# A change to a kernel

A Trainium2 kernel in raw Bass. Each change is traced through the code before it is run; then its result is given, and at the end why.

## The inputs

From the reference program:

~~~python
D_MODEL = 1024
BATCH = 1
SEQ = 1024
DEPTH = 1
DEC_BATCH = 8
DEC_SEQ = 8
PAST_LEN = 2048
PAGE_SIZE = 128
H_ATT = 8
HEAD_DIM = 64
ATT_W = H_ATT * HEAD_DIM
IDX_HEADS = 4
IDX_DIM = 64
TOPK_MAX = 256
Q_BLOCK = 128
H_RET = 8
RET_DK = 64
RET_DV = 64
RET_W = H_RET * RET_DV
RET_CHUNK = 128
ROPE_BASE = 10000.0
NUM_BUCKETS = 32
MAX_DISTANCE = 1024
N_GROUPS = 4
EXPERTS_PER_GROUP = 8
N_EXPERTS = N_GROUPS * EXPERTS_PER_GROUP
TOP_EXPERTS = 2
D_EXPERT = 256
NORM_EPS = 1e-6
GN_EPS = 1e-5
IN_SIZES = (ATT_W, ATT_W, ATT_W, IDX_HEADS * IDX_DIM, IDX_DIM, IDX_HEADS,
            H_RET * RET_DK, H_RET * RET_DK, RET_W, RET_W)
N_IN = sum(IN_SIZES)
kernel_name = "hybrid_dsa_retention_hmoe_step"
_drawn_inputs = setup_inputs
def setup_inputs(seed: int = 0) -> dict:
    key = jax.random.key(seed)
    ks = jax.random.split(key, 24)
    n_pages = PAST_LEN // PAGE_SIZE
    n_phys = (DEC_BATCH * n_pages * 5) // 4
    def nrm(k, shape, s=1.0):
        return s * jax.random.normal(k, shape, jnp.float32)
    perm = jax.random.permutation(ks[6], n_phys)
    page_table = perm[: DEC_BATCH * n_pages].reshape(DEC_BATCH, n_pages).astype(jnp.int32)
    return {
        "x_prompt": nrm(ks[0], (BATCH, SEQ, D_MODEL)),
        "x_sample": nrm(ks[1], (DEC_BATCH, DEC_SEQ, D_MODEL)),
        "cache_k": nrm(ks[2], (DEPTH, n_phys, PAGE_SIZE, H_ATT, HEAD_DIM)),
        "cache_v": nrm(ks[3], (DEPTH, n_phys, PAGE_SIZE, H_ATT, HEAD_DIM)),
        "cache_kidx": nrm(ks[4], (DEPTH, n_phys, PAGE_SIZE, IDX_DIM)),
        "state_ret": nrm(ks[5], (DEPTH, DEC_BATCH, H_RET, RET_DK, RET_DV), 0.5),
        "page_table": page_table,
        "rel_bias": nrm(ks[7], (NUM_BUCKETS, H_ATT), 0.5),
        "ln1_g": 1.0 + nrm(ks[8], (DEPTH, D_MODEL), 0.02),
        "w_in": nrm(ks[9], (DEPTH, D_MODEL, N_IN), D_MODEL ** -0.5),
        "q_norm_g": 1.0 + nrm(ks[10], (DEPTH, HEAD_DIM), 0.02),
        "k_norm_g": 1.0 + nrm(ks[11], (DEPTH, HEAD_DIM), 0.02),
        "ret_gn_g": 1.0 + nrm(ks[12], (DEPTH, RET_W), 0.02),
        "ret_gn_b": nrm(ks[13], (DEPTH, RET_W), 0.02),
        "w_out": nrm(ks[14], (DEPTH, ATT_W + RET_W, D_MODEL), (ATT_W + RET_W) ** -0.5),
        "ln2_g": 1.0 + nrm(ks[15], (DEPTH, D_MODEL), 0.02),
        "w_group": nrm(ks[16], (DEPTH, D_MODEL, N_GROUPS), D_MODEL ** -0.5),
        "w_expert": nrm(ks[17], (DEPTH, D_MODEL, N_EXPERTS), D_MODEL ** -0.5),
        "w_gate": nrm(ks[18], (DEPTH, N_EXPERTS, D_MODEL, D_EXPERT), D_MODEL ** -0.5),
        "w_up": nrm(ks[19], (DEPTH, N_EXPERTS, D_MODEL, D_EXPERT), D_MODEL ** -0.5),
        "w_down": nrm(ks[20], (DEPTH, N_EXPERTS, D_EXPERT, D_MODEL), D_EXPERT ** -0.5),
    }
def setup_inputs(seed=0):
    import zlib
    import numpy as np
    out = dict(_drawn_inputs(seed))
    spreads = {}
    factors = {'q_norm_g': 7.645, 'k_norm_g': 2.755, 'ret_gn_g': 3.246, 'ret_gn_b': 2.744, 'ln2_g': 2.864}
    for name, (base, spread) in spreads.items():
        noise = np.random.default_rng([zlib.crc32(name.encode()), seed]).standard_normal(out[name].shape)
        drawn = base * np.exp(spread * noise) if base else spread * noise
        out[name] = __import__('jax').numpy.asarray(drawn.astype(out[name].dtype))
    for name, factor in factors.items():
        out[name] = (out[name] * factor).astype(out[name].dtype)
    return out
~~~

## The kernel

This version passes the check below. Parts that the changes do not touch are left out, as marked.

~~~python
from contextlib import ExitStack
import numpy as np
import concourse.bass as bass
from concourse import mybir
ALU = mybir.AluOpType
ACT = mybir.ActivationFunctionType
F32 = mybir.dt.float32
BF16 = mybir.dt.bfloat16
U32 = mybir.dt.uint32
I32 = mybir.dt.int32
AX_X = mybir.AxisListType.X
P = 128
D = 1024
KD = D // P
SEQ = 1024
# ... lines 16 to 18 left out
NT = SEQ // P
TILES = NT + 1
# ... lines 21 to 45 left out
def rows_of(i):
    return P if i < NT else NS
def cols_of(i):
    return slice(i * P, i * P + rows_of(i))
def column_groups(i, n):
    if i < NT:
# ... lines 52 to 70 left out
def first_norm_and_index(nc, S, A, g_dram, identity_dram, w, w_dram, z, nat, rows_out, tables, casts, weights):
    share = -(-len(tables) // (TILES - 2))
    with ExitStack() as ctx:
        sb = lambda n, s, d=F32: ctx.enter_context(nc.sbuf_tensor("n1_" + n, s, d))
        sem = stage_semaphores(nc, ctx, "n1_")
# ... lines 76 to 96 left out
        def _(sp):
            for i in range(TILES):
                if i >= 3:
                    sp.wait_ge(xn_ready, i - 2)
                sp.dma_start(x[:rows_of(i), i % 3, :], S["x_rows"](i)).then_inc(x_loaded[i % 3], 16)
# ... lines 102 to 112 left out
        def _(act):
            act.dma_start(w, w_dram).then_inc(w_loaded, 16)
            def norm(i):
                n = rows_of(i)
# ... lines 117 to 122 left out
            def take(i):
                n = rows_of(i)
# ... lines 125 to 130 left out
            def take_turned(i):
                act.wait_ge(i_turned, i + 1)
                nc.scalar.activation(A["qiT"][:, :, cols_of(i)], psT[i % 2][:, 0:2, :rows_of(i)], ACT.Copy)
                nc.scalar.activation(A["kiT"][:, cols_of(i)], psT[i % 2][:, 2, :rows_of(i)], ACT.Copy).then_inc(i_taken, 1)
# ... lines 135 to 142 left out
        def _(dve):
            link = Chain(dve, dve_done)
            dve.wait_ge(g_loaded, 16)
            def norm(i):
                n = rows_of(i)
# ... lines 148 to 154 left out
            def take_turned(i):
                n = rows_of(i)
# ... lines 157 to 159 left out
            def spread(i):
                n = rows_of(i)
# ... lines 162 to 181 left out
        def _(pe):
            def turn(i):
                n = rows_of(i)
# ... lines 185 to 203 left out
            def turn_back(i):
                n = rows_of(i)
# ... lines 206 to 219 left out
        def _(pool):
            for i in range(TILES):
                pool.wait_ge(nat_ready, i + 1)
                pool.dma_start(rows_out(i), nat[:rows_of(i), i % 2, 256:320]).then_inc(stored[i % 2], 16)
            pool.wait_ge(stored[0], 16 * ((TILES + 1) // 2))
            pool.wait_ge(stored[1], 16 * (TILES // 2))
def gate_and_scores(nc, S, A, X, w, w_gate_loaded, skewed):
    FIRST = PAST + DS - SEQ
    blocks = list(range(TOPK // P, NT))
# ... lines 229 to 236 left out
    order = []
    given = [0]
    def gate_steps(n):
        for g in range(given[0], min(given[0] + n, KD * len(gate_units))):
            order.append(("gate", g))
        given[0] = min(given[0] + n, KD * len(gate_units))
    gate_steps(KD)
    for q in range(len(bias_parts)):
        order.append(("bias", q))
        gate_steps(1)
    for p in range(8):
        order.append(("pair", p))
        gate_steps(1)
        order.append(("keys", p))
        gate_steps(1)
    for m in range(KP):
        order.append(("heads", m))
        gate_steps(1)
        order.append(("pair", 8 + m))
        gate_steps(1)
        if m:
            order.append(("sum", m - 1))
    order.append(("sum", KP - 1))
    for p in range(13, len(pairs)):
        order.append(("pair", p))
        gate_steps(2)
        order.append(("keys", p - 5))
        gate_steps(2)
    order.append(("keys", 15))
    gate_steps(3)
    for m in range(KP, 2 * KP):
        order.append(("heads", m))
        gate_steps(3)
        if m > KP:
            order.append(("sum", m - 1))
    gate_steps(KD * len(gate_units))
    order.append(("sum", 2 * KP - 1))
    with ExitStack() as ctx:
        sb = lambda n, s, d=F32: ctx.enter_context(nc.sbuf_tensor("x_" + n, s, d))
        sem = stage_semaphores(nc, ctx, "x_")
# ... lines 277 to 298 left out
        def _(sp):
            sp.dma_start(rb[:, :], S["rel_bias"]).then_inc(b_loaded, 16)
            sp.dma_start(hot, S["c_onehot"]).then_inc(b_loaded, 16)
            with nc.allow_non_contiguous_dma(reason="small pieces of the sample queries"):
# ... lines 303 to 307 left out
                for b in range(DB):
                    for h in range(IH):
                        row = b % 4 * 32 + h * DS
                        sp.dma_start(ws[row:row + DS, b // 4:b // 4 + 1], A["wi"][b * DS:(b + 1) * DS, NT, h:h + 1]
# ... lines 312 to 330 left out
        def _(pe):
# ... lines 332 to 386 left out
            for kind, n in order:
# ... lines 388 to 400 left out
        def _(act):
            def take_gate(q):
                b, t = gate_units[q]
                act.wait_ge(g_ready, q + 1)
                tiles = min(3, NT - t)
                dst = A["mixT"][:, t * D:(t + tiles) * D].rearrange("p (i k t) -> p i k t", i=tiles, k=KD)[:, :, PAIRS + b, :]
                ins = nc.scalar.activation(dst, psG[q % 2][:, :tiles * P].rearrange("p (i t) -> p i t", i=tiles), ACT.Silu)
                if t + 3 > NT:
                    ins = nc.scalar.activation(A["ret"](NT)[:, b, :], psG[q % 2][:, tiles * P:tiles * P + NS], ACT.Silu)
# ... lines 410 to 437 left out
            for kind, n in order:
# ... lines 439 to 449 left out
        def _(dve):
            link = Chain(dve, dve_done)
            link(nc.vector.memset(X["lo"][:, :], 0.0))
            link(nc.vector.memset(X["hi"][:, :], 0.0))
            def weigh_pair(p):
                i, k0, n, h0 = pairs[p]
                acc = X["sc"](i)[:, k0:k0 + n]
                for hh in range(2):
                    u, h = 2 * p + hh, h0 + hh
                    dve.wait_ge(s_taken, u + 1)
                    if h == 0:
                        ins = nc.vector.tensor_scalar(acc, r[:, u % R_BUFS, :n], A["wi"][:, i, h:h + 1], None, ALU.mult)
                    else:
                        ins = nc.vector.scalar_tensor_tensor(acc, r[:, u % R_BUFS, :n], A["wi"][:, i, h:h + 1], acc, ALU.mult, ALU.add)
                    ins.then_inc(r_used, 1)
                    dve.wait_ge(r_used, u + 1)
                if k0 + n == (i + 1) * P and h0 == IH - 2:
                    sc = X["sc"](i)
                    nc.vector.tensor_reduce(X["lo"][:, i:i + 1], sc, AX_X, ALU.min)
                    link(nc.vector.tensor_reduce(X["hi"][:, i:i + 1], sc, AX_X, ALU.max))
                    d = sc[:, i * P:]
                    link(nc.vector.tensor_tensor(d, d, A["causal"][:, :], ALU.add))
            def weigh_heads(m):
                g, part = m // KP, key_parts[m % KP]
                n = 512 if part else NS
                if m == 0:
                    dve.wait_ge(w_loaded, 16 * DB * IH)
                dve.wait_ge(heads_ready, m + 1)
                if m >= 2:
                    dve.wait_ge(row_ready, m - 1)
                nc.vector.tensor_scalar(wsum[:, m % 2, :n], psQ[:, :n], 0.0, ws[:, g:g + 1], ALU.max, ALU.mult).then_inc(heads_weighed, 1)
            for kind, n in order:
                if kind == "pair":
                    weigh_pair(n)
                elif kind == "heads":
                    weigh_heads(n)
# ... lines 486 to 491 stand in the diff
    for q in range(TILES):
        turns_in[3 * q + 1].append(("q", q))
        turns_in[3 * q + 3].append(("k", q))
        turns_in[3 * q + 8].append(("o", q))
    for q in range(TILES):
        turns_in[SECOND + 3 * q + (3 if q < 2 else 2)].append(("qa", q))
        turns_in[SECOND + 3 * q + 3].append(("ka", q))
    turn_no = {t: n for n, t in enumerate(t for some in turns_in for t in some)}
    turned_by = lambda kind, q: turn_no[kind, q] + 1
    halving_in = {3 * p + 2: (2 * p, 2 * p + 1) for p in range(TILES)}
    halving_in.update({SECOND + 2 + n - 2 * TILES: (n,) for n in range(2 * TILES, BISECT)})
    CHOOSE = SECOND + 2 + BISECT - 2 * TILES
    blocks = list(range(TOPK // P, NT))
    with ExitStack() as ctx:
        sb = lambda n, s, d=F32: ctx.enter_context(nc.sbuf_tensor("x2_" + n, s, d))
        sem = stage_semaphores(nc, ctx, "x2_")
        ps = lambda n, s: ctx.enter_context(nc.psum_tensor("x2_" + n, s, F32))
        w, w_loaded = A["w"], A["w_loaded"]
        att_piece = lambda i: A["mixT"][:, i * D:i * D + W]
        ka_piece = lambda i: A["kaF"][:, i * W:(i + 1) * W]
        va_piece = lambda i: A["va"][:, i, :]
        by_pair = lambda piece: piece.rearrange("p (a t) -> p a t", a=PAIRS)
        z = [A["qk_s"][:, :, :, :].rearrange("p c a t -> p (c a t)"), A["va_s"]]
        nat = sb("nat", [P, 2, W])
        vexp = [att_piece(hh) for hh in range(2)]
        on, scaled = att_piece(2), by_pair(att_piece(3))
        qpT, kpT = [by_pair(att_piece(4 + j)) for j in range(2)], [by_pair(att_piece(6 + j)) for j in range(2)]
        s0 = A["kaF"][:, :4 * W].rearrange("p (b a e) -> p b a e", b=DB, a=PAIRS)
        kp_bufs = [ka_piece(4), ka_piece(5), va_piece(3)]
        vr_bufs = [ka_piece(6), ka_piece(7), va_piece(0)]
        kp = lambda q: kp_bufs[q % 2 if q else 2]
        vr = lambda q: vr_bufs[q % 2 if q else 2]
        t = [A["va"][:, 1 + j // 2, j % 2 * 256:j % 2 * 256 + 256].rearrange("p (h r) -> p h r", h=H) for j in range(4)]
        intra = [by_pair(va_piece(4 + hh)) for hh in range(2)]
        o, osq, oT = va_piece(6), va_piece(7), va_piece(7)
        state = sb("state", [P, PAIRS, HD])
        st = sb("st", [P, 4, H])
        ssq, rms, rstd = sb("ssq", [P, 2, H]), sb("rms", [P, 2, H]), sb("rstd", [P, 2, H])
        psZ = [ps(f"psZ{j}", [P, W]) for j in range(2)]
        psT, psI, psO, psU = ps("psT", [P, PAIRS, P]), ps("psI", [P, 2, PAIRS, P]), ps("psO", [P, 2, PAIRS, P]), ps("psU", [P, PAIRS, P])
        z_ready, z_taken = sem("z_ready"), sem("z_taken")
        rotated = [sem("q_rotated"), sem("k_rotated")]
        normed = [sem("q_normed"), sem("k_normed")]
        ssq_ready, head_rooted = [sem("q_ssq_ready"), sem("k_ssq_ready")], [sem("q_rooted"), sem("k_rooted")]
        turned, t_taken, dve_done = sem("turned"), sem("t_taken"), sem("dve_done")
        scores_ready, intra_ready, intra_used = sem("scores_ready"), sem("intra_ready"), sem("intra_used")
        o_ready, oT_ready, oN_ready, o_taken = sem("o_ready"), sem("oT_ready"), sem("oN_ready"), sem("o_taken")
        update_ready, state_ready = sem("update_ready"), sem("state_ready")
        centred, squared, var_ready, rooted, on_ready, ret_ready = (sem("centred"), sem("squared"), sem("var_ready"), sem("rooted"),
                                                                  sem("on_ready"), sem("ret_ready"))
        s0_loaded, v_spread, su_ready, su_taken, s0_stored = sem("s0_loaded"), sem("v_spread"), sem("su_ready"), sem("su_taken"), sem("s0_stored")
        k_stored, v_stored, state_stored = sem("k_stored"), sem("v_stored"), sem("state_stored")
        found, left = sb("found", [P, TILES]), sb("left", [P, TILES])
        act_halve, begin_halving, count_keys, move_bounds, junk = bisection(nc, sb, sem, A, X)
        block = ctx.enter_context(nc.Block())
        @block.sync
        def _(sp):
            sp.dma_start(w[:, 2, :, :], S["w_in"][:, VR:VR + W].rearrange("(k p) n -> p k n", p=P)).then_inc(w_loaded[2], 16)
            for half in range(2):
                for b in range(DB):
                    sp.dma_start(s0[half * HD:(half + 1) * HD, b, :, :],
                                 S["state_ret"][b].rearrange("(pr hh) d e -> hh d pr e", hh=2)[half]).then_inc(s0_loaded, 16)
            sp.wait_ge(su_taken, PAIRS)
            for half in range(2):
                for b in range(DB):
                    sp.dma_start(S["ret_sample"][b].rearrange("(pr hh) d e -> hh d pr e", hh=2)[half],
                                 s0[half * HD:(half + 1) * HD, b, :, :]).then_inc(s0_stored, 16)
            for c, col in enumerate((QA, KA, VA)):
                sp.wait_ge(z_ready, SECOND - 3 + c + 1)
                sp.dma_start(w[:, c, :, :], S["w_in"][:, col:col + W].rearrange("(k p) n -> p k n", p=P)).then_inc(w_loaded[c], 16)
            sp.wait_ge(state_ready, NT)
            for half in range(2):
                sp.dma_start(S["ret_prompt"].rearrange("(pr hh) d e -> hh d pr e", hh=2)[half],
                             state[half * HD:(half + 1) * HD, :, :]).then_inc(state_stored, 16)
            sp.wait_ge(T["skewed"], 16 * 2 * H)
            for h in range(H):
                if h % 4 == 0:
                    sp.wait_ge(z_ready, UNITS - 2 + h // 4)
                src = S["skew"][h].rearrange("p l -> (p l)")
                src = src[P - 1:P - 1 + P * (SEQ + P - 1)].rearrange("(p l) -> p l", l=SEQ + P - 1)[:, :SEQ]
                sp.dma_start(T["bias"][:, h, :], src).then_inc(T["bias_loaded"][h // 2], 16)
            sp.wait_ge(s0_stored, 16 * 2 * DB)
            sp.wait_ge(state_stored, 32)
# ... lines 575 to 581 stand in the diff
                pool.wait_ge(z_taken, SECOND + 3 * a + 3)
                pool.dma_start(S["v_rows"](i), A["va"][:n, i, :]).then_inc(v_stored, 16)
            pool.wait_ge(k_stored, 16 * TILES)
            pool.wait_ge(v_stored, 16 * TILES)
        @block.tensor
# ... lines 587 to 593 stand in the diff
                    pe.wait_ge(z_taken, u - 1)
                for k in range(KD):
                    for rows, of in column_groups(i, W):
                        mm = nc.tensor.matmul(psZ[u % 2][rows, :of.stop - of.start], A["uT"][:, k, cols_of(i)], w[:, c, k, of],
# ... lines 598 to 604 stand in the diff
                elif kind == "k":
                    pe.wait_ge(rotated[1], q + 1)
                    src = kp(q)
                elif kind == "o":
                    pe.wait_ge(on_ready, q + 1)
                    src = on
                else:
                    c = 0 if kind == "qa" else 1
                    pe.wait_ge(normed[c], q + 1)
                    src = nat[:, c, :]
                if turn_no[kind, q]:
                    pe.wait_ge(t_taken, turn_no[kind, q])
                for b in range(PAIRS):
                    mm = nc.tensor.transpose(psT[:, b, :n], src[:n, b * P:(b + 1) * P], A["identity"][:n, :n])
                mm.then_inc(turned, 1)
            def scores(q):
                n = rows_of(order[q])
                pe.wait_ge(t_taken, turned_by("k", q))
                if q:
                    pe.wait_ge(intra_ready, q)
                    pe.wait_ge(o_taken, 1)
                for h in range(H):
                    half = slice(h % 2 * HD, h % 2 * HD + HD)
                    mm = nc.tensor.matmul(psI[:n, h % 2, h // 2, :n], kpT[q % 2][half, h // 2, :n], qpT[q % 2][half, h // 2, :n],
                                          start=True, stop=True)
                mm.then_inc(scores_ready, 1)
            def sample_output():
                pe.wait_ge(intra_ready, 1)
                pe.wait_ge(z_taken, 3)
                pe.wait_ge(s0_loaded, 16 * 2 * DB)
                for h in range(H):
                    mm = nc.tensor.matmul(psO[:HD, h % 2, h // 2, :HD], vr(0)[:NS, h * HD:(h + 1) * HD], intra[h % 2][:NS, h // 2, :NS],
                                          start=(h < 2), stop=False, skip_group_check=True)
                mm.then_inc(intra_used, 1)
                pe.wait_ge(intra_used, 1)
# ... lines 640 to 666 left out
                pe.wait_ge(su_taken, min(q, PAIRS))
                if q > 1:
                    pe.wait_ge(state_ready, q - 1)
                for pr in range(PAIRS):
                    mm = nc.tensor.matmul(psU[:, pr, :], kp(q)[:, pr * P:(pr + 1) * P], vr(q)[:, pr * P:(pr + 1) * P],
                                          start=True, stop=True)
                mm.then_inc(update_ready, 1)
            def sample_update(pr):
                pe.wait_ge(v_spread, 2 * (pr + 1))
                if pr:
                    pe.wait_ge(su_taken, pr)
                    pe.wait_ge(state_ready, pr)
                for hh in range(2):
                    mm = nc.tensor.matmul(psU[hh * HD:(hh + 1) * HD, :, :].rearrange("p a b -> p (a b)"),
                                          kp(0)[:NS, (2 * pr + hh) * HD:(2 * pr + hh + 1) * HD], vexp[hh][:NS, :], start=True, stop=True)
                mm.then_inc(su_ready, 1)
            for u in range(UNITS + 1):
                p, c = divmod(u, 3)
                if u < UNITS:
                    project(u)
                for kind, q in turns_in[u]:
                    turn(kind, q)
                if u == 6:
                    sample_output_back()
                if c == 1 and 1 <= p <= TILES:
                    scores(p - 1)
                if u == 5:
                    sample_output()
                if c == 2 and 2 <= p <= TILES:
                    output(p - 1)
                    update(p - 1)
                if u in (7, 10, 13, 16):
                    sample_update((u - 7) // 3)
        @block.scalar
        def _(act):
# ... lines 702 to 708 stand in the diff
                    if p < TILES:
                        if p >= 3:
                            act.wait_ge(update_ready, p - 2)
                        dst = vr(p)[:n, :]
                    else:
                        dst = A["va"][:n, i, :]
                    for rows, of in column_groups(i, W):
                        ins = nc.scalar.activation(dst[:, of], psZ[u % 2][rows, :of.stop - of.start], ACT.Copy)
                    ins.then_inc(z_taken, 1)
                elif p < TILES:
                    if p:
                        act.wait_ge(rotated[c], p)
                    for rows, of in column_groups(i, W):
                        ins = nc.scalar.activation(z[c][:n, of], psZ[u % 2][rows, :of.stop - of.start], ACT.Copy)
                    ins.then_inc(z_taken, 1)
                else:
                    if q == 0:
                        act.wait_ge(rotated[c], TILES)
                        if c == 0:
                            act.wait_ge(turned, turned_by("q", NT))
                    else:
                        act.wait_ge(normed[c], q)
                        act.wait_ge(turned, turned_by("qa" if c == 0 else "ka", q - 1))
                        if c == 1:
                            act.wait_ge(k_stored, 16 * q)
                    for rows, of in column_groups(i, W):
                        nc.scalar.activation(z[c][:n, of], psZ[u % 2][rows, :of.stop - of.start], ACT.Copy)
# ... lines 736 to 742 stand in the diff
                    if q >= 2:
                        act.wait_ge(o_ready, q - 1)
                    nc.scalar.activation(qpT[q % 2][:, :, :n], psT[:, :, :n], ACT.Copy).then_inc(t_taken, 1)
                elif kind == "k":
                    if q >= 2:
                        act.wait_ge(scores_ready, q - 1)
                    nc.scalar.activation(kpT[q % 2][:, :, :n], psT[:, :, :n], ACT.Copy).then_inc(t_taken, 1)
                elif kind == "o":
                    if q:
                        act.wait_ge(ret_ready, q)
                    for b in range(PAIRS):
                        ins = nc.scalar.activation(scaled[:, b, :n], psT[:, b, :n], ACT.Identity, bias=A["gn_bT"][:, b:b + 1],
                                                   scale=A["gn_gT"][:, b:b + 1])
                    ins.then_inc(t_taken, 1)
# ... lines 757 to 763 stand in the diff
                n = rows_of(order[q])
                if q == 0:
                    act.wait_ge(oN_ready, 1)
                    nc.scalar.activation(o[:n, :], psI[:n, 0, :, :].rearrange("p a t -> p (a t)"), ACT.Copy).then_inc(o_taken, 1)
                else:
                    act.wait_ge(o_ready, q + 1)
                    act.wait_ge(on_ready, q)
                    nc.scalar.activation(o[:, :].rearrange("p (pr hh e) -> p hh pr e", hh=2, e=HD), psO[:, :, :, :HD], ACT.Copy
                                         ).then_inc(o_taken, 1)
            for u in range(UNITS + 1):
                p, c = divmod(u, 3)
                if u < UNITS:
                    take(u)
                for kind, q in turns_in[u]:
                    take_turned(kind, q)
                if u == 5:
                    act.wait_ge(o_ready, 1)
                    nc.scalar.activation(oT[:HD, :].rearrange("p (pr hh e) -> p hh pr e", hh=2, e=HD), psO[:HD, :, :, :HD], ACT.Copy
                                         ).then_inc(oT_ready, 1)
                if u == 6:
                    take_output(0)
                if c == 2 and 2 <= p <= TILES:
                    take_output(p - 1)
                if c == 0 and 0 <= p - 2 < TILES:
                    n = rows_of(order[p - 2])
                    act.wait_ge(centred, p - 1)
                    nc.scalar.activation(osq[:n, :], o[:n, :], ACT.Square).then_inc(squared, 1)
                if c == 1 and 0 <= p - 2 < TILES:
                    n = rows_of(order[p - 2])
# ... lines 793 to 799 stand in the diff
                    act_halve(act, it)
        @block.vector
        def _(dve):
            link = Chain(dve, dve_done)
            link(nc.vector.memset(state[:, :, :], 0.0))
            begin_halving(link)
            def rotate(p, c):
                i = order[p]
                n = rows_of(i)
                r = HD // 2
                dve.wait_ge(z_taken, 3 * p + c + 1)
                if c == 0:
                    if p:
                        dve.wait_ge(turned, turned_by("q", p - 1))
                    out = nat[:n, 0, :]
                else:
                    if p >= 3:
                        dve.wait_ge(update_ready, p - 2)
                    out = kp(p)[:n, :]
                z4 = z[c][:n, :].rearrange("p (h s r) -> p h s r", h=H, s=2)
                o4 = out.rearrange("p (h s r) -> p h s r", h=H, s=2)
                o3 = out.rearrange("p (h e) -> p h e", h=H)
                cos = A["cos"][:n, i, :].unsqueeze(1).to_broadcast([n, H, r])
                sin = A["sin"][:n, i, :].unsqueeze(1).to_broadcast([n, H, r])
                tv = [t[j][:n, :, :] for j in range(4)]
                nc.vector.tensor_tensor(tv[0], z4[:, :, 0, :], cos, ALU.mult)
                nc.vector.tensor_tensor(tv[1], z4[:, :, 1, :], sin, ALU.mult)
                nc.vector.tensor_tensor(tv[2], z4[:, :, 0, :], sin, ALU.mult)
                link(nc.vector.tensor_tensor(tv[3], z4[:, :, 1, :], cos, ALU.mult))
                nc.vector.tensor_tensor(o4[:, :, 0, :], tv[0], tv[1], ALU.subtract)
                link(nc.vector.tensor_tensor(o4[:, :, 1, :], tv[2], tv[3], ALU.add))
                decay = A["decay"][c][:n, 1 if i == NT else 0, :].unsqueeze(2).to_broadcast([n, H, HD])
                nc.vector.tensor_tensor(o3, o3, decay, ALU.mult).then_inc(rotated[c], 1)
            def mask(q):
                i = order[q]
                n = rows_of(i)
# ... lines 836 to 838 left out
                m = A["ret_mask"][:n, 1 if i == NT else 0, :n].unsqueeze(1).to_broadcast([n, PAIRS, n])
# ... lines 840 to 853 left out
                else:
                    dve.wait_ge(su_ready, pr)
                for hh in range(2):
                    h = 2 * pr + hh
                    nc.vector.tensor_tensor(vexp[hh][:NS, :].rearrange("p (b e) -> p b e", b=DB),
                                            A["own_seq"][:NS, :].unsqueeze(2).to_broadcast([NS, DB, HD]),
                                            vr(0)[:NS, h * HD:(h + 1) * HD].unsqueeze(1).to_broadcast([NS, DB, HD]),
                                            ALU.mult).then_inc(v_spread, 1)
            def move_sample_state(pr):
                dve.wait_ge(su_ready, pr + 1)
                link(nc.vector.tensor_tensor(s0[:, :, pr, :], psU[:, :, :].rearrange("p a (b e) -> p (a b) e", e=HD), s0[:, :, pr, :], ALU.add))
                nc.vector.tensor_scalar(s0[:, :, pr, :], s0[:, :, pr, :], A["gamma_chunk"][:, 1, pr:pr + 1], None, ALU.mult).then_inc(su_taken, 1)
            heads = lambda a, n: a[:n, :].rearrange("p (h e) -> p h e", h=H)
            each = lambda a, n: a.unsqueeze(2).to_broadcast([n, H, HD])
            def centre(q):
                n = rows_of(order[q])
                dve.wait_ge(o_taken, q + 1)
                link(nc.vector.tensor_reduce(st[:n, 0, :], heads(o, n), AX_X, ALU.add))
                link(nc.vector.tensor_scalar(st[:n, 0, :], st[:n, 0, :], 1.0 / HD, None, ALU.mult))
                nc.vector.tensor_tensor(heads(o, n), heads(o, n), each(st[:n, 0, :], n), ALU.subtract).then_inc(centred, 1)
            def variance(q):
                n = rows_of(order[q])
                dve.wait_ge(squared, q + 1)
                link(nc.vector.tensor_reduce(st[:n, 3, :], heads(osq, n), AX_X, ALU.add))
                nc.vector.tensor_scalar(st[:n, 1, :], st[:n, 3, :], 1.0 / HD, GN_EPS, ALU.mult, ALU.add).then_inc(var_ready, 1)
            def normalise(q):
                n = rows_of(order[q])
                dve.wait_ge(rooted, q + 1)
                link(nc.vector.reciprocal(st[:n, 3, :], st[:n, 2, :]))
                if q:
                    dve.wait_ge(turned, turned_by("o", q - 1))
                nc.vector.tensor_tensor(heads(on, n), heads(o, n), each(st[:n, 3, :], n), ALU.mult).then_inc(on_ready, 1)
            def finish(q):
                i = order[q]
                n = rows_of(i)
# ... lines 889 to 900 stand in the diff
                ins = nc.vector.tensor_tensor(out, heads(z[c], n), each(rstd[:n, c, :], n), ALU.mult)
                if c == 1:
                    link(ins)
                    ins = nc.vector.tensor_tensor(out, out, A["gk"][:n, :].unsqueeze(1).to_broadcast([n, H, HD]), ALU.mult)
                ins.then_inc(normed[c], 1)
            def choose(i):
                s = X["sc"](i)
                n = s.shape[1]
                above, band, place = junk[:, :n], junk[:, SEQ:SEQ + n], A["va"][:, 6:8, :].rearrange("p i w -> p (i w)")[:, :n]
                link(nc.vector.tensor_scalar(above, s, X["hi"][:, i:i + 1], None, ALU.is_gt, ALU.add, accum_out=found[:, i:i + 1]))
                link(nc.vector.scalar_tensor_tensor(band, s, X["lo"][:, i:i + 1], above, ALU.is_ge, ALU.subtract))
                link(nc.vector.tensor_scalar(left[:, i:i + 1], found[:, i:i + 1], -1.0, float(TOPK), ALU.mult, ALU.add))
                link(nc.vector.tensor_tensor_scan(place, band, band, 0.0, ALU.add, ALU.max))
                link(nc.vector.scalar_tensor_tensor(band, place, left[:, i:i + 1], band, ALU.is_le, ALU.mult))
                link(nc.vector.scalar_tensor_tensor(X["mask"](i), band, -1.0, above, ALU.add, ALU.add))
            def choose_for_sample(step):
                s, lo, hi, c = X["sc_s"][:, :], X["lo"][:NS, NT:], X["hi"][:NS, NT:], slice(NT, NT + 1)
                above, place = junk[:NS, :NK], X["sc_spare"][:NS, :]
                by_row = lambda a: a[:, :PAST].rearrange("q (k r) -> q r k", r=16)
                half = NK // 2
                if step == 0:
                    link(nc.vector.tensor_scalar(above, s, hi, None, ALU.is_gt, ALU.add, accum_out=found[:NS, c]))
                elif step == 1:
                    link(nc.vector.tensor_scalar(left[:NS, c], found[:NS, c], -1.0, float(TOPK), ALU.mult, ALU.add))
                    link(nc.vector.scalar_tensor_tensor(s, s, lo, above, ALU.is_ge, ALU.subtract))
                elif step == 2:
                    link(nc.vector.tensor_tensor_scan(place[:, :half], s[:, :half], s[:, :half], 0.0, ALU.add, ALU.max))
                elif step == 3:
                    link(nc.vector.tensor_tensor_scan(place[:, half:], s[:, half:], s[:, half:], place[:, half - 1:half], ALU.add, ALU.max))
                elif step == 4:
                    link(nc.vector.scalar_tensor_tensor(s, place, left[:NS, c], s, ALU.is_le, ALU.mult))
                elif step == 5:
                    link(nc.vector.scalar_tensor_tensor(X["mask_s"][:, PAST:], s[:, PAST:], -1.0, above[:, PAST:], ALU.add, ALU.add))
                    link(nc.vector.scalar_tensor_tensor(X["mask_s"][:, :PAST].rearrange("q (r k) -> q r k", r=16), by_row(s), -1.0,
                                                        by_row(above), ALU.add, ALU.add))
            for u in range(UNITS + 1):
# ... lines 937 to 942 left out
                    if 1 <= p - 2 < TILES:
                        centre(p - 2)
                    if p < TILES:
                        rotate(p, 0)
                    if p == 2:
                        centre(0)
                    if TILES <= p < 2 * TILES:
                        sum_squares(p - TILES, 0)
                elif c == 1:
                    if 0 <= p - 2 < TILES:
                        variance(p - 2)
                    if p < TILES:
                        rotate(p, 1)
                    if 1 <= p <= TILES:
                        mask(p - 1)
                    if 0 <= p - 2 < TILES:
                        normalise(p - 2)
                    if p >= TILES:
                        scale_heads(p - TILES, 0)
                        sum_squares(p - TILES, 1)
                elif p >= TILES:
                    scale_heads(p - TILES, 1)
                if u == 5:
                    spread_values(0)
                if u in (8, 11, 14, 17):
                    pr = (u - 8) // 3
                    move_sample_state(pr)
                    if pr + 1 < PAIRS:
                        spread_values(pr + 1)
                for it in halving_in.get(u, ()):
                    if it:
                        move_bounds(dve, it - 1)
                    count_keys(dve, it)
                if u == CHOOSE:
                    move_bounds(dve, BISECT - 1)
                if 0 <= u - CHOOSE < len(blocks) - 1:
                    for i in blocks[:2] if u == CHOOSE else blocks[u - CHOOSE + 1:u - CHOOSE + 2]:
                        choose(i)
                if 0 <= u - CHOOSE - len(blocks) + 1:
                    choose_for_sample(u - CHOOSE - len(blocks) + 1)
def bisection(nc, sb, sem, A, X):
    def view(i):
        return X["sc"](i) if i < NT else X["sc_s"][:, :]
    blocks = list(range(TOPK // P, NT))
    on_act = [NT, NT - 1, blocks[1]]
    on_dve = [i for i in blocks if i not in on_act]
    c0 = blocks[0]
    two, mid, nmid, count = sb("two", [P, TILES]), sb("mid", [P, TILES]), sb("nmid", [P, TILES]), sb("count", [P, TILES])
    want, up, down = sb("want", [P, TILES]), sb("up", [P, TILES]), sb("down", [P, TILES])
    junk = sb("junk", [P, sum(view(i).shape[1] for i in on_dve)], BF16)
    junk_at = [sum(view(i).shape[1] for i in on_dve[:j]) for j in range(len(on_dve) + 1)]
    junk_act = X["junk_act"]
    mid_ready, act_counted, dve_counted, dve_step = sem("mid_ready"), sem("act_counted"), sem("dve_counted"), sem("dve_step")
    lo, hi = X["lo"], X["hi"]
    STEPS = 8
    def act_step(act, it):
        act.wait_ge(mid_ready, it + 1)
        for j, i in enumerate(on_act):
            n = rows_of(i)
            if it or j:
                act.wait_ge(act_counted, it * len(on_act) + j)
            nc.scalar.activation(junk_act[:n, :view(i).shape[1]], view(i), ACT.Sign, bias=nmid[:n, i:i + 1],
                                 accum_out=count[:n, i:i + 1]).then_inc(act_counted, 1)
    def dve_begin(link):
        for i in blocks + [NT]:
            n = view(i).shape[1]
            link(nc.vector.memset(want[:, i:i + 1], float(2 * TOPK - n if i in on_act else TOPK)))
        link(nc.vector.memset(count[:, :], 0.0))
        link(nc.vector.tensor_reduce(lo[:NS, NT:NT + 1], X["sc_s"][:, :], AX_X, ALU.min))
        link(nc.vector.tensor_reduce(hi[:NS, NT:NT + 1], X["sc_s"][:, :], AX_X, ALU.max))
        d = X["sc_s"][:, PAST:]
        link(nc.vector.tensor_tensor(d, d, A["causal_s"][:NS, :], ALU.add))
    def count_keys(dve, it):
        base = it * STEPS
        nc.vector.tensor_tensor(two[:, c0:], lo[:, c0:], hi[:, c0:], ALU.add).then_inc(dve_step, 1)
        dve.wait_ge(dve_step, base + 1)
# ... lines 1019 to 1038 left out
def prompt_attention(nc, A, X, T):
    units = [(i, pr) for i in reversed(range(NT)) for pr in range(PAIRS)]
    place = lambda i: NT - 1 - i
# ... lines 1042 to 1044 left out
    with ExitStack() as ctx:
        sb = lambda n, s, d=F32: ctx.enter_context(nc.sbuf_tensor("a_" + n, s, d))
        sem = stage_semaphores(nc, ctx, "a_")
# ... lines 1048 to 1050 left out
        probT = A["w"][:, 2, :, :].rearrange("p k n -> p (k n)").rearrange("p (j a b t) -> p j a b t", j=2, a=2, b=NT)
# ... lines 1052 to 1063 left out
        keys = A["kaF"][:, :NT * W].rearrange("p (i a t) -> p i a t", i=NT, a=PAIRS)
# ... lines 1065 to 1107 left out
                        mm = nc.tensor.matmul(psO[half(hh), u % 2, :P], A["va"][:, b, h * HD:(h + 1) * HD],
                                              probT[:, u % 2, hh, b, :], start=(b == 0), stop=(b == i),
                                              tile_position=(0, hh * HD), skip_group_check=True)
# ... lines 1111 to 1179 left out
def sample_attention(nc, S, A, X):
# ... lines 1181 to 1193 left out
    with ExitStack() as ctx:
        sb = lambda n, s, d=F32: ctx.enter_context(nc.sbuf_tensor("s_" + n, s, d))
        sem = stage_semaphores(nc, ctx, "s_")
# ... lines 1197 to 1332 left out
        def _(dve):
# ... lines 1334 to 1371 left out
            def take_output(b):
                dve.wait_ge(o_turned, b + 1)
                for hh in range(2):
                    half = slice(hh * HD, (hh + 1) * HD)
                    ins = nc.vector.tensor_copy(
                        A["att"](NT)[half, :, b * DS:(b + 1) * DS],
# ... lines 1378 to 1415 left out
def output_projection(nc, S, A, M, E, R, lg_ps):
    LAST = TILES - 1
    tile = lambda q: q - 1 if q else NT
    rows = lambda q: rows_of(tile(q))
    NR = NG + NE
    with ExitStack() as ctx:
        sb = lambda n, s, d=F32: ctx.enter_context(nc.sbuf_tensor("o_" + n, s, d))
        sem = stage_semaphores(nc, ctx, "o_")
# ... lines 1424 to 1438 left out
        both, before = sb("both", [P, 2, NE], BF16), sb("before", [P, 3, NE], BF16)
# ... lines 1440 to 1475 left out
        def _(pe):
            def project_sample():
                for k in range(KD):
                    if k % 2 == 0:
                        pe.wait_ge(w_loaded[k // 2], 16)
                    for group, of in column_groups(NT, D):
                        mm = nc.tensor.matmul(ps[group, 0, of], A["mix"](NT)[:, k, :], w[:, k, of], start=(k == 0), stop=(k == KD - 1),
# ... lines 1483 to 1679 left out
def experts(nc, S, A, M, E, R):
# ... lines 1681 to 1688 left out
    with ExitStack() as ctx:
        sb = lambda n, s, d=F32: ctx.enter_context(nc.sbuf_tensor("e_" + n, s, d))
        sem = stage_semaphores(nc, ctx, "e_")
# ... lines 1692 to 1719 left out
        y_of = lambda c, i: (room[0][:rows_of(i), (c * TILES + i) * D:(c * TILES + i + 1) * D] if c * TILES + i < ROWS else
                             room[1][:rows_of(i), (c * TILES + i - ROWS) * D:(c * TILES + i - ROWS + 1) * D])
# ... lines 1722 to 1724 left out
        def combine_rows(engine, c, last):
            for v in range(UNITS):
                engine.wait_ge(y_stored[v], last * 16 + 16)
            for i in range(TILES):
                engine.dma_start(y_of(c, i), S["y"][c * TOK + i * P:c * TOK + i * P + rows_of(i), :]).then_inc(y_loaded[c][i], 16)
            for i in range(c, TILES, 2):
                engine.wait_ge(ready, i + 1)
                engine.dma_start(S["out_rows"](i), M["h"](i)[:rows_of(i), :]).then_inc(out_stored[c], 16)
# ... lines 1733 to 1768 left out
        def _(pool):
            def gather(v, column, n):
# ... lines 1771 to 1773 left out
                if isinstance(n, int):
                    pool.sem_inc(ids_ready, 1)
# ... lines 1776 to 1778 left out
                pool.sem_inc(gathers, 1)
                pool.indirect_dma_start(xg[:, v, :], None, S["xn"], bass.IndirectOffsetOnAxis(ap=of, axis=0),
                                        bounds_check=TOK - 1, oob_is_err=False).then_inc(x_loaded[v], 16)
            def scatter(v, column, n):
# ... lines 1783 to 1785 left out
                pool.sem_inc(scatters, 1)
# ... lines 1787 to 1796 left out
            def overflow(it, v):
                u = it * UNITS + v
                for q in range(max(2 * (u - 4), 0), min(2 * (u - 3), 2 * TILES)):
                    c, i = divmod(q, TILES)
                    m = rows_of(i)
# ... lines 1802 to 1823 left out
            pool.sem_inc(gathers, 1)
# ... lines 1825 to 1907 left out
        def _(dve):
# ... lines 1909 to 1964 left out
            for i in range(TILES):
                n = rows_of(i)
# ... lines 1967 to 1974 left out
        sem = stage_semaphores(nc, ctx, name)
# ... lines 1976 to 2045 left out
def build(nc, a, outs, c):
    dram = lambda n, s, d=F32: nc.dram_tensor(n, s, d, kind="Internal").ap()
    xp, xs = a["x_prompt"][0], a["x_sample"].rearrange("b t d -> (b t) d")
    row = lambda p, s: (lambda i: p[cols_of(i), :] if i < NT else s)
    flat = lambda k: row(outs[k][0, 0].rearrange("s h e -> s (h e)"), outs[k + 4][0].rearrange("b t h e -> (b t) (h e)"))
    k_rows, v_rows = flat(2), flat(3)
    S = {
        "w_in": a["w_in"][0], "w_out": a["w_out"][0],
        "state_ret": a["state_ret"][0], "k_rows": k_rows, "v_rows": v_rows, "rel_bias": a["rel_bias"], "w_group": a["w_group"][0], "w_expert": a["w_expert"][0],
        "w_gate": a["w_gate"][0], "w_up": a["w_up"][0], "w_down": a["w_down"][0],
        "cache_k": a["cache_k"][0].rearrange("n (g r) h e -> (n g) (r h e)", r=4),
        "cache_v": a["cache_v"][0].rearrange("n (g r) h e -> (n g) (r h e)", r=4),
# ... lines 2058 to 2066 left out
    with ExitStack() as top:
# ... lines 2068 to 2078 left out
        of_tile = lambda buf, i, a: buf[:, i * a * P:i * a * P + a * rows_of(i)].rearrange("p (a t) -> p a t", a=a)
# ... lines 2080 to 2095 left out
        with ExitStack() as early:
            A["kaF"], A["va"] = sb(early, "kaF", [P, PAIRS * TOK]), sb(early, "va", [P, TILES, W])
            A["ka"] = lambda i: of_tile(A["kaF"], i, PAIRS)
# ... lines 2099 to 2101 left out
            for i in range(first, NT):
                at[i] = sum((q + 1) * P for q in range(first, i))
            total = at[NT - 1] + NT * P
# ... lines 2105 to 2112 left out
            with ExitStack() as st:
# ... lines 2114 to 2123 left out
                w_gate = A["mixT"][:, :NT * D].rearrange("p (k c n) -> p k c n", k=KD, c=2)[:, :, 0, :]
# ... lines 2125 to 2127 left out
                with ExitStack() as nt:
# ... lines 2129 to 2132 left out
                    tables = [(dst[:, :NT, :], c[n][:SEQ].rearrange("(i p) r -> p i r", p=P)) for dst, n in ((A["cos"], "cos"), (A["sin"], "sin"))]
                    tables += [(dst[:NS, NT, :], c[n][SEQ:]) for dst, n in ((A["cos"], "cos"), (A["sin"], "sin"))]
# ... lines 2135 to 2159 left out
            load_constants(nc, "l4_", [], [(A["qaT_s"], A["att"](NT), 1.0, 0.0), (A["kaT_s"], A["ka"](NT), 1.0, 0.0),
                                    (A["va_s"][:NS, :], A["va"][:NS, NT, :], 1.0, 0.0)])
# ... lines 2162 to 2164 left out
        M["h"] = lambda i: (A["mixT"][:, i * D:(i + 1) * D] if i < NT else A["h_s"][:, :])
# ... lines 2166 to 2189 left out
        kind, key = name.split("_", 1)
# ... lines 2191 to 2195 left out
~~~

## The check

Each version is built for the chip and then run in the instruction-level simulator with its race detector on. The run must end, and the outputs must be finite and agree with the reference within bounds. A version can fail by a data race, a semaphore race, a deadlock, NaN or inf, wrong values, a read of memory that it has not written, or a refusal by the build. The simulator fills memory that was never written with NaN and refuses most reads of bytes that still belong to an earlier tile.

## Change 1, to the kernel above

~~~diff
--- before.py
+++ after.py
@@ -486,6 +486,7 @@
             dve.wait_ge(row_taken, 2 * KP)
 def mixers(nc, S, A, X, T):
     order = [NT] + list(range(NT))
+    order_2 = list(range(TILES))
     UNITS = 2 * 3 * TILES
     SECOND = 3 * TILES
     turns_in = [[] for _ in range(UNITS + 1)]
@@ -575,7 +576,7 @@
         @block.gpsimd
         def _(pool):
             for a in range(TILES):
-                i = order[a]
+                i = order_2[a]
                 n = rows_of(i)
                 pool.wait_ge(normed[1], a + 1)
                 pool.dma_start(S["k_rows"](i), nat[:n, 1, :]).then_inc(k_stored, 16)
@@ -587,7 +588,7 @@
         def _(pe):
             def project(u):
                 p, c = divmod(u, 3)
-                i = order[p % TILES]
+                i = order[p] if p < TILES else order_2[p - TILES]
                 if p % TILES == 0:
                     pe.wait_ge(w_loaded[c], 16 if p == 0 else 32)
                 if u >= 2:
@@ -598,7 +599,7 @@
                                               start=(k == 0), stop=(k == KD - 1), tile_position=(0, rows.start), skip_group_check=True)
                 mm.then_inc(z_ready, 1)
             def turn(kind, q):
-                n = rows_of(order[q])
+                n = rows_of((order_2 if kind in ("qa", "ka") else order)[q])
                 if kind == "q":
                     pe.wait_ge(rotated[0], q + 1)
                     src = nat[:, 0, :]
@@ -702,7 +703,7 @@
             def take(u):
                 p, c = divmod(u, 3)
                 q = p % TILES
-                i = order[q]
+                i = order[q] if p < TILES else order_2[q]
                 n = rows_of(i)
                 act.wait_ge(z_ready, u + 1)
                 if c == 2:
@@ -736,7 +737,7 @@
                         ins = nc.scalar.activation(nat[:n, c, of], psZ[u % 2][rows, :of.stop - of.start], ACT.Square)
                     ins.then_inc(z_taken, 1)
             def take_turned(kind, q):
-                i = order[q]
+                i = (order_2 if kind in ("qa", "ka") else order)[q]
                 n = rows_of(i)
                 act.wait_ge(turned, turned_by(kind, q))
                 if kind == "q":
@@ -757,7 +758,7 @@
                 elif kind == "qa":
                     nc.scalar.activation(A["att"](i), psT[:, :, :n], ACT.Copy, scale=A["gqT"][:, 0:1]).then_inc(t_taken, 1)
                 else:
-                    if q == 1:
+                    if q == 0:
                         act.wait_ge(s0_stored, 16 * 2 * DB)
                     nc.scalar.activation(A["ka"](i), psT[:, :, :n], ACT.Copy).then_inc(t_taken, 1)
             def take_output(q):
@@ -793,7 +794,7 @@
                     act.wait_ge(var_ready, p - 1)
                     nc.scalar.activation(st[:n, 2, :], st[:n, 1, :], ACT.Sqrt).then_inc(rooted, 1)
                 if p >= TILES and c < 2 and u < UNITS:
-                    n = rows_of(order[p - TILES])
+                    n = rows_of(order_2[p - TILES])
                     act.wait_ge(ssq_ready[c], p - TILES + 1)
                     nc.scalar.activation(rms[:n, c, :], ssq[:n, c, :], ACT.Sqrt).then_inc(head_rooted[c], 1)
                 for it in halving_in.get(u, ()):
@@ -889,12 +890,12 @@
                 dve.wait_ge(t_taken, turned_by("o", q))
                 nc.vector.tensor_tensor(A["ret"](i), scaled[:, :, :n], A["ret"](i), ALU.mult).then_inc(ret_ready, 1)
             def sum_squares(a, c):
-                n = rows_of(order[a])
+                n = rows_of(order_2[a])
                 dve.wait_ge(z_taken, SECOND + 3 * a + c + 1)
                 link(nc.vector.tensor_reduce(rstd[:n, c, :], heads(nat[:, c, :], n), AX_X, ALU.add))
                 nc.vector.tensor_scalar(ssq[:n, c, :], rstd[:n, c, :], 1.0 / HD, EPS, ALU.mult, ALU.add).then_inc(ssq_ready[c], 1)
             def scale_heads(a, c):
-                n = rows_of(order[a])
+                n = rows_of(order_2[a])
                 dve.wait_ge(head_rooted[c], a + 1)
                 link(nc.vector.reciprocal(rstd[:n, c, :], rms[:n, c, :]))
                 out = heads(nat[:, c, :], n)
~~~

### Trace

1. Hunks in order.
 - Hunk 1 adds `order_2 = list(range(TILES))`, which is tiles 0..8. `order` stays [8, 0..7].
 - Hunk 2: the Pool stores pick `S["k_rows"](i)`, `S["v_rows"](i)` and `A["va"][:n, i, :]` by `order_2`.
 - Hunk 3: `project` picks the uT columns by `order_2` for p >= 9.
 - Hunk 4: `turn` picks the row count for qa and ka.
 - Hunk 5: `take` picks the tile, and so the `va` slot, in the second pass.
 - Hunk 6: `take_turned` picks `A["att"](i)` and `A["ka"](i)`.
 - Hunk 7: the wait on `s0_stored` moves from q == 1 to q == 0.
 - Hunks 8 and 9: row counts for the root, `sum_squares` and `scale_heads`.

2. Numbers: TILES = 9, NT = 8, SECOND = 27, UNITS = 54. Second-pass position a has units 27+3a, 28+3a and 29+3a. The old tile at a = 0 was 8, and at a >= 1 it was a-1. The new tile is a. Each prompt tile 0..7 is therefore produced three units earlier, and the sample tile moves from units 27-29 to 51-53.

3. Do all users agree on the tile? `project`, `take`, `turn`, `take_turned`, the root, both DVE helpers and the Pool loop all use `order_2` for p >= 9. At a = 0 every n is 128; at a = 8 every n is 64. `project` uses `order[p] if p < TILES`, so p = 8 gives tile 7 as before. `column_groups(i, W)` receives the same i in PE and ACT, so the grouped sample layout in `psZ` matches. The row counts close.

4. Is `nat` or `z` reused too early at a = 0, now with 128 rows? `act.wait_ge(rotated[c], TILES)` covers the last `rotate` of z[c], and `act.wait_ge(turned, turned_by("q", NT))` covers the last transpose from `nat[:, 0]`. For q >= 1 the waits on `normed`, `turned` and `k_stored` count positions, not tiles. Closed by those two lines.

5. `A["att"](i)` against the pieces of mixT. The qa turns fall at units 30, 33, 35, 38, 41, 44, 47, 50, 53.
 - att(0) and att(1) are `vexp`, last read by `sample_update(3)` at u = 16 on PE. PE signals `turned` for qa 0 much later, and matmuls complete in program order.
 - att(2) is `on`, last read by turn ("o", 8) at u = 32. ACT takes that turn before qa 2 at u = 35.
 - att(3) is `scaled`, written at u = 32 and read by `finish(8)`. Its write is now at u = 38, behind `pe.wait_ge(normed[0], 4)`, which `scale_heads(3, 0)` raises on DVE at u = 37. The DVE call site of `finish` is left out. At a = 3 that chain leaves several units for it.
 - att(4) is `qpT[0]`, last read by `output(8)` at u = 29 and written at u = 41. att(6) is `kpT[0]`, last read by `scores(8)` at u = 28.
 No early overwrite is shown here.

6. `A["ka"](i)` against s0 (ka pieces 0..3), `kp_bufs` (4, 5) and `vr_bufs` (6, 7). ka 0 now lands in piece 0 at u = 30. Does it overtake the state store? The new `if q == 0: act.wait_ge(s0_stored, 16 * 2 * DB)` requires all 256, every store. Can that hang? SP issues those stores after `su_taken` reaches 4 (DVE u = 17) and before its wait for `z_ready` 25, so nothing in them depends on u = 30. Pieces 4..7 are written at u = 42..51, while `update(8)` reads `kp(8)` and `vr(8)` at u = 29. Closed.

7. Low slots of `va`. `take` with c == 2 writes va(a) at u = 29+3a.
 - va(0) is `vr(0)`, written at u = 29. Its last reader is `spread_values(3)` at u = 17, and PE's `sample_update(3)` waits for `v_spread` 8 before later units.
 - va(1) and va(2) hold `t`, last used by `rotate(8, 1)` at u = 25, and written at 32 and 35. ACT has already waited for `rotated[c]` = 9.
 - va(3) is `kp(0)`, written at 38. va(4) and va(5) are `intra`, written at 41 and 44, and read by `output(8)` at 29.
 These close.

8. High slots of `va`. `o` is va(6) and `osq` is va(7); both are finished with by `normalise(8)` at u = 31. But `choose` also takes `place = A["va"][:, 6:8, :]...[:, :n]`. With n = 384 for block 2 up to 1024 for block 7, every `choose` writes va(6), and blocks 4..7 also reach va(7). The old `take` wrote tile 6 at u = 50 and tile 7 at u = 53. The new one writes them at u = 47 and u = 50.

9. What orders ACT's `take(47)` against `choose`? For c == 2 and p >= 9 it waits only for `z_ready`, here 48. The strongest earlier DVE wait on ACT is `act.wait_ge(ssq_ready[c], p - TILES + 1)` at u = 46, value 7. DVE raises it in `sum_squares(6, 1)`, which stands before the `choose` call of u = 46. Only a `choose` from u <= 45 is therefore ordered before the write. In the old code the write at u = 50 followed the matching wait at u = 49, which covered `choose` through u = 48.

10. When does the last `choose` run? CHOOSE = SECOND + 2 + BISECT - 18 = BISECT + 11, and the value of BISECT is in the lines left out. Six blocks take five units, CHOOSE..CHOOSE+4, because two go first. `choose_for_sample` then takes steps 0..5 at CHOOSE+5..CHOOSE+10, which must be <= 54, so CHOOSE <= 44. The old limit, last `choose` <= 48, also gives CHOOSE <= 44. Both limits meet at 44, and packing two blocks into the first unit makes sense if the schedule is full. The new order needs CHOOSE + 4 <= 45, so CHOOSE <= 41 and BISECT <= 30.

11. With CHOOSE at 44: ACT copies the V projection of tile 6 into va(6) at u = 47, while DVE runs `choose(5)` at 46, `choose(6)` at 47 and `choose(7)` at 48, all writing `place` over va(6). No DVE line in `choose` waits for `z_taken` or the store. Pool's `pool.dma_start(S["v_rows"](i), A["va"][:n, i, :])` for a = 6 waits for `z_taken` 48 and then reads the same bytes beside those DVE writes. The Trainium skill's architecture overview says engines run in parallel and are ordered only through semaphores, so nothing separates them. va(7) at u = 50 is covered by `ssq_ready[1]` at u = 49, after `choose(7)`. CHOOSE of 42 or 43 leaves the same fault at va(6).

12. Remaining places. The `T["bias"]` loads wait for `z_ready` 52 and 53, which count units and not tiles. The final Pool waits are still 16 * 9. No semaphore changes its incrementer. The copies of `A["va"](NT)` and `A["ka"](NT)` into the sample buffers come after `mixers`. These hold.

13. Weighing: the address moves of mixT and kaF hold, and the `s0_stored` wait was moved correctly. The scan scratch in va(6:8) was safe only because tile 6 arrived at u = 50. Moved to u = 47, the write is unordered with `choose` unless BISECT is 30 or less, and the full-looking schedule points above that. The forecast is an unordered ACT write against DVE scratch writes on va(6), reported ahead of the wrong V values it would also give.

Verdict before the run: it fails with a data race (chance of passing: 30 in 100).

### Result

The version failed with a data race.

~~~text
RaceCondition: Single-core race (core 0)
WRITE(va) without proper synchronization with prior op WRITE(va) which is Activation instruction #403, but this WRITE is only synchronized with Activation instructions through #401.
Prior Instruction I-3426 : ACT Activation wait:S[x2_z_ready]>=48 out=[dt.float32@va_set+3072:[[4608, 128], [1, 512]]] in=[dt.float32@x2_psZ1_set:[[512, 128], [1, 512]], 0, 1, 0] func=ActivationFunctionType.Copy  update:S[x2_z_taken]++1
Current Instruction I-4775 : DVE TensorScalarPtr wait:S[x2_dve_done]>=156 out=[dt.float32@va_set+3072:[[4608, 128], [1, 896]]] in=[dt.bfloat16@x2_junk_set+1024:[[2688, 128], [1, 896]], 0, dt.bfloat16@x2_junk_set+1024:[[2688, 128], [1, 896]]] op0=AluOpType.add reverse0=False op1=AluOpType.max reverse1=False apply_transpose=False is_tensor_scalar_addr=False is_scalar_tensor_tensor=True is_tensor_tensor_scan=True negate_second_output=False  update:S[x2_dve_done]++1
~~~

## Trying a fix

Step 11 found this: I-3426 is `take(47)` (`z_ready`>=48) filling `va` slot 6 at offset 3072; I-4775 is the 896-column scan of `choose(6)`. Without a new wait, scratch must avoid tiles arriving before the last choice; slots 7 and 8, filled at units 50 and 53, supply 1024 columns.

~~~diff
--- before.py
+++ after.py
@@ -908,5 +908,5 @@
                 s = X["sc"](i)
                 n = s.shape[1]
-                above, band, place = junk[:, :n], junk[:, SEQ:SEQ + n], A["va"][:, 6:8, :].rearrange("p i w -> p (i w)")[:, :n]
+                above, band, place = junk[:, :n], junk[:, SEQ:SEQ + n], A["va"][:, 7:9, :].rearrange("p i w -> p (i w)")[:, :n]
                 link(nc.vector.tensor_scalar(above, s, X["hi"][:, i:i + 1], None, ALU.is_gt, ALU.add, accum_out=found[:, i:i + 1]))
                 link(nc.vector.scalar_tensor_tensor(band, s, X["lo"][:, i:i + 1], above, ALU.is_ge, ALU.subtract))
~~~

Slot 6 is left to ACT. Slot 7 is written at unit 50, after the wait on `ssq_ready[1]` that covers every `choose` through unit 48; slot 8 follows at 53. `osq` in slot 7 ends at unit 31, and nine slots hold the slice. The remaining risk is a left-out alias of slot 8, or of another buffer against the earlier prompt tiles. Passing is likely. Chance of passing: 84 in 100.

The patched version passed the check.

The passing run confirms that `place` in slots 7 and 8 is free of reported conflicts; the patched version was not run on a chip. The patch cures the fault, since `take(47)` no longer shares bytes with `choose`. It adds no wait and keeps the new tile order and the overlap. The possible alias in left-out lines, which the forecast named as a risk, raised no report. The order of `take(50)` after `place` still needs the last `choose` by unit 48, which depends on BISECT in the lines left out.

## Why change 1 failed

The deciding rule is in the architecture overview page of the Trainium skill: engines run in parallel and only semaphores order them. Before the change, tile 6 was taken at u = 50, behind ACT's wait on `ssq_ready[1]` at u = 49, which covered every `choose`. On a chip the scan could overwrite V of tile 6, or the copy could overwrite `place` (not run).

The trace in hindsight. Steps 8, 9 and 11 decided it: the scratch, the missing wait, and `take(47)` against `choose`. One step is false in a detail. Step 7 has "Its last reader is `spread_values(3)` at u = 17"; that call comes from `pr = (14 - 8) // 3` = 2, so it stands at u = 14, and u = 17 makes no spread. The closure survives.

Steps 10 and 11 rested on the unprinted BISECT. The failing run settles that CHOOSE is above 41. It is likely 43: "through #401" fits a `choose(6)` at DVE u = 46, before the `head_rooted` wait of u = 47. The case at 44 was only a supposition. Step 5 left the call site of `finish` open; the pass of the patched version raises no objection there.

To carry over. When a change reorders the tiles of a pass, list every scratch view laid over a tile's slot, and recount whether the wait before the slot's new write time still covers the last scratch use on the other engine.
